# A change to a kernel

A Trainium2 kernel in Tile. Each change is traced through the code before it is run; then its result is given, and at the end why.

## The inputs

From the reference program:

~~~python
D_MODEL = 1024
BATCH = 1
SEQ = 1024
DEPTH = 1
GRID_W = 64
CTX_LEN = 256
EPS = 1e-6
SSD_HEADS = 16
SSD_HEAD_DIM = 64
SSD_INNER = SSD_HEADS * SSD_HEAD_DIM
SSD_GROUPS = 2
SSD_HPG = SSD_HEADS // SSD_GROUPS
SSD_STATE = 128
SSD_CONV = 3
SSD_CHUNK = 128
BC_WIDTH = SSD_GROUPS * SSD_STATE
XBC_WIDTH = SSD_INNER + 2 * BC_WIDTH
DA_HEADS = 4
DA_QK_DIM = 64
DA_V_DIM = 2 * DA_QK_DIM
DA_INNER = DA_HEADS * DA_V_DIM
Q_BLOCK = 128
ROPE_BASE = 10000.0
ROPE_AXIS_DIM = DA_QK_DIM // 2
MIX_WIDTH = SSD_INNER + DA_INNER
SPLITS = (SSD_INNER,
          SSD_INNER + XBC_WIDTH,
          SSD_INNER + XBC_WIDTH + 2 * SSD_HEADS,
          SSD_INNER + XBC_WIDTH + 2 * SSD_HEADS + DA_INNER,
          SSD_INNER + XBC_WIDTH + 2 * SSD_HEADS + 2 * DA_INNER)
IN_WIDTH = SPLITS[-1] + DA_INNER
D_FF = 2816
FFN_CONV = 3
kernel_name = 'hybrid_ssd_diffattn_dit_block'
F32 = jnp.float32
_first_inputs = setup_inputs
~~~

The reference program's inputs, by name, type and shape:

~~~text
x: float32 [1, 1024, 1024]
c: float32 [1, 1024]
ctx: float32 [1, 256, 1024]
c_ctx: float32 [1024]
w_mod: float32 [1, 1024, 6144]
b_mod: float32 [1, 6144]
norm1_g: float32 [1, 1024]
w_in: float32 [1, 1024, 4128]
conv_w: float32 [1, 3, 1536]
conv_b: float32 [1, 1536]
a_log: float32 [1, 2, 16]
dt_bias: float32 [1, 2, 16]
d_skip: float32 [1, 2, 16]
ssd_norm_g: float32 [1, 1024]
lam_q1: float32 [1, 64]
lam_k1: float32 [1, 64]
lam_q2: float32 [1, 64]
lam_k2: float32 [1, 64]
subln_g: float32 [1, 128]
w_out: float32 [1, 1536, 1024]
norm2_g: float32 [1, 1024]
w_up: float32 [1, 1024, 5632]
ffn_conv_w: float32 [1, 3, 2816]
ffn_conv_b: float32 [1, 2816]
w_down: float32 [1, 2816, 1024]
final_g: float32 [1024]
~~~

## The kernel

This version passes the check below. Parts that the changes do not touch are left out, as marked.

~~~python
import math
from contextlib import ExitStack
import numpy as np
import concourse.bass as bass
import concourse.tile as tile
from concourse import mybir
F32 = mybir.dt.float32
F32R = mybir.dt.float32r
AF = mybir.ActivationFunctionType
ALU = mybir.AluOpType
AX = mybir.AxisListType
PSUM = bass.MemoryType.PSUM
DRAM = bass.MemoryType.DRAM
P = 128
D = 1024
KT = D // P
SEQ = 1024
CTX = 256
TOK = SEQ + CTX
NT = TOK // P
CT = CTX // P
NL = SEQ // P
NH = 16
HD = 64
INNER = 1024
NG = 2
NS = 128
DA_H = 4
QK = 64
VD = 128
FF = 2816
NJ = FF // P
EPS = 1e-6
LAM_INIT = 0.8 - 0.6 * math.exp(-0.3 * 0)
GRID_W = 64
A_FILL = 0.9
ENG_B = "ppppdp"
ENG_R = "pdppdp"
LAG = 1
O_LO = "vvvv"
DG_ACT = (0, 1)
V_FIRST = 0
WM_AHEAD = 4
DEC_ACT = ()
TOK_LAG = 2
PP_BUFS = 2
VPS = 4
M_RATE = 1, 1, 1
WM_BUFS = 4
N_PRE = 4
LATE0 = 4
LATE_N = 8
F32_FROM = 2
WT_ENG = "aad"
AHEAD = 1
G_BUFS = 3
HB_BUFS = 2
Z_BUFS = 2
T_BUFS = 2
S_COST = 3.4
M_COST = 1.2
G_LONG = 3.3
G_A = 1.1
G_B = 2.3
N_EARLY = 2
E_B22 = "gvvv"
E_S1 = "vvvv"
E_T1 = "vvvv"
E_S3 = "vgvv"
E_S2 = "vvvv"
E_T2 = "vvvv"
E_T3 = "vvvv"
E_S4 = "gvvv"
E_T4 = "vgvv"
# ... lines 75 to 81 stand in the diff
D_LO = dict(B11="v", B12="v", B21="v", B22="v", T1="v", T2="v", T3="v", T4="v")
D_W = "ggggggg"
D_S = "gggg"
U_BUFS = 2
Y_STEP0 = 3
B_FILL = 1.1
U_X, U_B, U_C, U_Z, U_Q, U_K = 0, 8, 10, 12, 20, 24
def r32(ap):
    return ap.bitcast(F32)
class Prog:
    def __init__(self, tc, io, dbg=None):
        self.tc, self.nc, self.io, self.dbg = tc, tc.nc, io, dbg or {}
        self.pin = False
    def pool(self, es, name, bufs=1, side="left", space=None):
        kw = dict(name=name, bufs=bufs, reuse_waits="tile")
        if space is not None:
            kw["space"] = space
        if space is None:
            kw["side"] = side
        if space is DRAM:
            kw.pop("reuse_waits")
        return es.enter_context(self.tc.tile_pool(**kw))
    def stat_pool(self, es, name, bufs):
        p = self.pool(es, name, bufs, space=PSUM)
        return lambda n: p.tile([P, 512], F32, tag="st", name=n)
    def split(self, hi, lo, src, lo_eng=None):
        nc = self.nc
        nc.scalar.copy(hi, src)
        (lo_eng or nc.vector).tensor_tensor(out=lo, in0=src, in1=hi, op=ALU.subtract)
    def load_w(self, src, kt=KT, w=P, gain=None):
        nc, wp = self.nc, self.wp
        raw = wp.tile([P, kt, w], F32, tag="raw", bufs=self.w_raw, name="w_raw")
        hi = wp.tile([P, kt, w], F32R, tag="hi", bufs=self.w_split, name="w_hi")
        lo = wp.tile([P, kt, w], F32R, tag="lo", bufs=self.w_split, name="w_lo")
        nc.sync.dma_start(raw, src)
        if gain is not None:
            nc.gpsimd.tensor_tensor(out=raw, in0=raw, in1=gain.unsqueeze(2).broadcast_to([P, kt, w]), op=ALU.mult)
        self.split(hi, lo, raw, nc.gpsimd)
        return hi, lo
    def pe(self, ins):
        if self.pin:
            self.tc.keep_in_program_order(ins)
        return ins
    def mm(self, out, lhsT, rhs, start=True, stop=True):
        self.pe(self.nc.tensor.matmul(out, lhsT=lhsT, rhs=rhs, start=start, stop=stop))
    def mm3(self, out, lhs, rhs, first, last):
        self.mm(out, lhs[0], rhs[0], first, False)
        self.mm(out, lhs[1], rhs[0], False, False)
        self.mm(out, lhs[0], rhs[1], False, last)
    def dense(self, out, w, xhi, xlo, t0, n):
        kt = w[0].shape[1]
        for k in range(kt):
            self.mm3(out, (w[0][:, k, :], w[1][:, k, :]),
                     (xhi[:, k, t0:t0 + n], xlo[:, k, t0:t0 + n]), k == 0, k == kt - 1)
    def col_sums(self, sp, pp, src):
        *_, part = self.col_sum_steps(sp, pp, src, len(src))
        return part
    def col_sum_steps(self, sp, pp, src, n):
        nc = self.nc
        for i, s in enumerate(src):
            m = s.shape[-1]
            sq = sp.tile([P, 512], F32, name="sq", bufs=self.sq_bufs)
            nc.scalar.activation(sq[:, :m], s, AF.Square)
            yield
            if i == 0:
                ps = pp("cs_ps")
            j = i % 4
            self.pe(nc.tensor.matmul(ps[32 * j:32 * j + 32, :m], lhsT=self.ones[:, :32], rhs=sq[:, :m], start=i < 4,
                                     stop=i >= n - 4, tile_position=(0, 32 * j)))
        part = sp.tile([P, 512], F32, name="part", bufs=1)
        nc.scalar.copy(part[:, :m], ps[:, :m])
        yield part[:, :m]
    def col_rstd(self, sp, pp, part, n_feat, s0=None):
        nc = self.nc
        nb = part.shape[-1] // P
        ps = pp("cr_ps")
        rhs = self.inv32[:, 0:2] if s0 is None else self.gsel
        w = 2 if s0 is None else 4
        for b in range(nb):
            self.mm(ps[:, b * w:b * w + w], part[:, b * P:(b + 1) * P], rhs)
# ... lines 162 to 182 left out
        ps = pp("bc_ps")
        ps = ps[:, :nb * P]
        self.mm(ps, self.ones, dg[:, :nb, :].rearrange("p b t -> p (b t)"))
        return ps
    def rstd_steps(self, sp, pp, src, n, n_feat, out=None):
        for part in self.col_sum_steps(sp, pp, src, n):
            yield
        rs = self.col_rstd(sp, pp, part, n_feat)
# ... lines 191 to 200 left out
    def token_rstd(self, sp, pp, src, n_feat):
        *_, out = self.rstd_steps(sp, pp, src, len(src), n_feat)
        return out
    def build(self):
        with ExitStack() as es:
# ... lines 206 to 223 left out
            def ssd_rest():
                self.rest = True
                for _ in sd:
# ... lines 227 to 230 left out
    def run(self, at, filler, fill, drain):
        debt = 0.0
        for tile_no, gap in at:
            debt += fill * gap
            while debt > 0:
                cost = next(filler, None)
# ... lines 237 to 241 left out
    def consts(self, es):
# ... lines 243 to 248 left out
        def ld(name, shape, src=None, eng=None):
            t = cp.tile(shape, F32, name="c_" + name)
            (eng or nc.gpsimd).dma_start(t, io[name] if src is None else src)
# ... lines 252 to 255 left out
        self.masks = ld("masks", [P, 3, P], eng=nc.scalar)
# ... lines 257 to 271 left out
        self.gf = ld("gf", [P, KT])
# ... lines 273 to 319 left out
    def late_loads(self):
# ... lines 321 to 330 left out
        for i, n in enumerate(("lq1", "lk1", "lq2", "lk2")):
            nc.sync.dma_start(lamv[:, i, :], io[n].broadcast_to([P, QK]))
    def startup(self, es):
# ... lines 334 to 350 left out
        def load_x(t):
            for k in range(0, KT, 4):
                sl = (slice(None), slice(k, k + 4), slice(t * 512, (t + 1) * 512))
                nc.sync.dma_start(xl[sl], io["xT"][sl])
        parts = ((1, xc, hc, 0, CTX), (0, xl, hl, 0, 512), (0, xl, hl, 512, 512))
        srcs = [[x[:, k, t0:t0 + n] for k in range(KT)] for v, x, h, t0, n in parts]
        load_x(0)
        pms = []
        def mod_mm(g, k0, k1):
            if k0 == 0:
                pms.append(pp.tile([P, 256], F32, tag="m", name="pm"))
# ... lines 362 to 370 left out
        def mod(g):
# ... lines 372 to 376 left out
            for v in range(2):
# ... lines 378 to 383 left out
                ks = slice(4 * g, 4 * g + 4)
                nc.vector.scalar_tensor_tensor(out=self.amod[:, v, ks], in0=self.modc[:, v, 8 + 4 * g:12 + 4 * g],
                                               scalar=1.0, in1=self.g1[:, ks], op0=ALU.add, op1=ALU.mult)
        def scaled(i, rs):
            for k, xs in enumerate(srcs[i]):
                (nc.gpsimd if k % 3 == 2 else nc.vector).tensor_tensor(out=xs, in0=xs, in1=rs, op=ALU.mult)
        def modulated(g, i):
            v, x, (hi, lo), t0, n = parts[i]
            for k in range(4 * g, 4 * g + 4):
# ... lines 393 to 395 left out
                self.split(hi[:, k, t0:t0 + n], lo[:, k, t0:t0 + n], xa, nc.gpsimd if k % 2 else nc.vector)
# ... lines 397 to 434 left out
    def load_v(self, half):
        nc = self.nc
        raw = self.vwp.tile([P, KT, 272], F32, name="vraw", bufs=1)
        w = [self.vwp.tile([P, KT, 272], F32R, name=f"vw{i}", bufs=2) for i in range(2)]
        nc.sync.dma_start(raw, self.io["wV"][half])
        for k in range(0, KT, 4):
            self.split(w[0][:, k:k + 4, :], w[1][:, k:k + 4, :], raw[:, k:k + 4, :], nc.gpsimd)
        self.vws.append(w)
# ... lines 443 to 470 left out
    def inproj(self, es, e_wp):
# ... lines 472 to 474 left out
        with ExitStack() as e, ExitStack() as e_mp:
            mod_i = iter(range(32))
            def mods(n):
                for _, c in zip(range(n), mod_i):
# ... lines 479 to 491 left out
            with ExitStack() as e2:
# ... lines 493 to 495 left out
                for n, (half, i) in enumerate(order):
                    if n == 2 * n_early:
                        for _ in self.late:
# ... lines 499 to 510 left out
                    if LATE0 <= n < 2 * n_early:
                        for _ in range(LATE_N):
                            next(self.late, None)
# ... lines 514 to 517 left out
                    else:
                        self.split(*vst, pv[:, :256])
                    nc.vector.tensor_copy(dtt[:, half, i, :], pv[:, 256:272])
                    for s, v in enumerate(vst):
# ... lines 522 to 530 left out
            with ExitStack() as e2:
# ... lines 532 to 534 left out
                for pair in range(2):
                    for u0, ctx, dst in ((U_K, True, self.kd), (U_Q, False, self.qd)):
                        (ca, la), (cb, lb) = unit(u0 + 2 * pair, ctx), unit(u0 + 2 * pair + 1, ctx)
                        def put(ab, r, t0, n):
                            hi = rp.tile([P, 512], F32R, name="rhi", bufs=3)
                            lo = rp.tile([P, 512], F32R, name="rlo", bufs=3)
                            if ctx:
                                self.split(hi[:, :n], lo[:, :n], r)
# ... lines 543 to 546 left out
                            for s, t in ((0, hi), (1, lo)):
                                nc.sync.dma_start(r32(dst[pair, :, s, ab, :, t0:t0 + n]), r32(t[:, :n]))
# ... lines 549 to 552 left out
                        for t in range(2):
                            sl = slice(t * 512, (t + 1) * 512)
# ... lines 555 to 562 left out
                        if pair == 0 and ctx:
                            self.dt_prep(pp)
                        else:
                            for _ in range(4):
                                self.decay_prep(gp, *next(prep))
            for a in prep:
                self.decay_prep(gp, *a)
            with ExitStack() as e2:
# ... lines 571 to 585 left out
                for u in range(12):
# ... lines 587 to 591 left out
                    if ctx:
                        late.append((u, y))
# ... lines 594 to 663 left out
    def zproj(self, es):
        nc = self.nc
        zp = self.pool(es, "zp", 2, side="right")
        for u in range(KT):
            w = self.load_w(self.io["wU"][U_Z + u])
            for t in range(2):
                p = self.pm.tile([P, 512], F32, tag="mm", name="pz")
                sl = slice(t * 512, (t + 1) * 512)
# ... lines 672 to 681 left out
    def attention(self, es):
# ... lines 683 to 685 left out
        def load_head(h):
            pair, hh = divmod(h, 2)
            S, K = [], []
            for c in range(2):
                hc = 2 * hh + c
                s = ap.tile([P, SEQ], F32R, name="S")
                nc.sync.dma_start(r32(s), r32(self.qd[pair, hc].rearrange("a b r t -> (a b r) t")))
                k2 = []
                for part in range(2):
                    kt = ap.tile([P, TOK], F32R, name=f"K{part}")
                    for dup in range(2):
                        nc.sync.dma_start(r32(kt[dup * 64:(dup + 1) * 64, :]),
                                          r32(self.kd[pair, hc, part].rearrange("b r t -> (b r) t")))
                    k2.append(kt)
                S.append(s), K.append(k2)
            v = []
            for s in range(1 if h >= F32_FROM else 2):
                vt = ap.tile([P, NT, VD], F32R, name=f"V{s}")
                nc.sync.dma_start(r32(vt), r32(self.vd[h, s]))
                v.append(vt)
            return S, K, v
        def scores(n, c, st):
            h, qt = divmod(n, NL)
            S, K, _ = heads[h]
# ... lines 710 to 714 left out
            acc = self.s0[:, qt, h:h + 1] if c == 0 else st[:, 4:5]
            nc.vector.tensor_reduce(out=st[:, c:c + 1], in_=sc, axis=AX.X, op=ALU.max, negate=True)
            nc.scalar.activation(et, sc, AF.Exp, bias=st[:, c:c + 1], accum_out=acc)
# ... lines 718 to 725 left out
        def transpose(n, w, wt, gi):
# ... lines 727 to 735 left out
            else:
                self.split(hi, lo, tr[:, :m, :])
# ... lines 738 to 752 left out
        wt, done, prev = None, None, None
        for n in range(n_all + 2):
# ... lines 755 to 761 left out
            if done is not None:
                values(*done)
                done = None
# ... lines 765 to 773 left out
            if prev is not None:
                if m % 2 == 0:
                    wt = [[ap.tile([P, 4, 256], F32R, name=f"wt{s}", bufs=4) for s in range(2)] for _ in range(3)]
# ... lines 777 to 780 left out
                if m % 2 == 1:
                    done = (m, wt)
                yield n, G_A if long else G_B
            prev = (n, st, [e0, e1]) if n < n_all else None
    def ssd(self, es):
# ... lines 786 to 801 left out
        def state(d, i, prev, xw, bt):
# ... lines 803 to 805 left out
            for g in range(NG):
                sl = slice(g * 512, (g + 1) * 512)
# ... lines 808 to 831 left out
        def main(c, g):
            i, cs, ks = c + CT, slice(c * P, (c + 1) * P), slice(4 * g, 4 * g + 4)
# ... lines 834 to 848 left out
            def go():
                xg = slice(g * 512, (g + 1) * 512)
# ... lines 851 to 862 left out
                for d, st in ((0, self.Hf), (1, hb)):
# ... lines 864 to 871 left out
                    ts.append(t)
# ... lines 873 to 883 left out
                late.append((yg, zc, ks, cs, e[5]))
                yield M_COST * 0.85
                if len(late) > LAG:
                    yield from finish()
            return go
        def finish():
            yg, zc, ks, cs, e = late.pop(0)
            pt = self.pm.tile([P, 4, P], F32, tag="mm", name="yt")
            for q in range(4):
                self.pe(nc.tensor.transpose(pt[:, q, :], yg[:, q * P:(q + 1) * P], self.ident))
            if e is nc.gpsimd:
                y = sp.tile([P, 4, P], F32, name="yt")
                nc.scalar.copy(y, pt)
            else:
                y = pt
            e.tensor_tensor(out=zc, in0=y, in1=zc, op=ALU.mult)
            nc.sync.dma_start(self.yd[ks, :, cs].rearrange("k p t -> p k t"), zc)
            yield M_COST * 0.43
# ... lines 902 to 904 left out
        for c in range(NL):
            units += [(main, (c, 0)), (main, (c, 1))]
            if c < NL - 1:
                units.append((fwd, (c + CT, c)))
        ready = []
        for n in range(len(units) + AHEAD):
            if n < len(units):
# ... lines 912 to 914 left out
                ready.append(f(*a))
            if n >= AHEAD:
                yield from ready.pop(0)()
        while late:
            yield from finish()
    def mixffn(self, es, ssd_rest, e_pm):
        nc, io = self.nc, self.io
        sls = [slice(t * 512, (t + 1) * 512) for t in range(2)]
        e_o, e_p2, e_x1, e_mx, e_ysl, e_ysr, e_ffn, e_ep, e_tp1 = (ExitStack() for _ in range(9))
# ... lines 924 to 935 left out
        for t in range(2):
            yo = [yop.tile([P, DA_H, 512], F32R, name=f"yo{i}") for i in range(2)]
            rc = self.col_rstd(op, p2, self.col_sums(op, p2, os[t]), VD, self.s0[:, 4 * t:4 * t + 4, :])
            for h, o in enumerate(os[t]):
# ... lines 940 to 942 left out
                self.split(yo[0][:, h, :], yo[1][:, h, :], o, nc.gpsimd if O_LO[h] == "g" else None)
            yos.append(yo)
# ... lines 945 to 958 left out
        def step(gen, n=1):
            r = None
            for _ in range(n):
                r = next(gen, r)
            return r
# ... lines 964 to 968 left out
        for dt in range(KT):
            wa = self.load_w(io["wO"][dt][:, 8:12, :], kt=4)
            nc.sync.dma_start(x1[:, dt, :], io["xT"][:, dt, :])
            for t in range(2):
# ... lines 973 to 976 left out
                if 2 * dt + t >= Y_STEP0:
                    y0 = step(yp) or y0
        *_, y0 = [y0] + list(yp)
# ... lines 980 to 983 left out
        st = bank = lambda name: pu.tile([P, 512], F32, tag="b", name=name)
        tpool = [self.pool(es, "tp0", 4)]
        wp = self.pool(es, "wu")
        def operand(t):
            return [tpool[t].tile([P, 4, 512], F32R, tag="T", name=f"T{i}") for i in range(2)]
        def raw_w(src):
            raw = wp.tile([P, KT, P], F32, name="wraw", bufs=4)
            raw = raw[:, :src.shape[1], :]
            nc.sync.dma_start(raw, src)
            return raw
        def parts(src, lo_eng=None):
            kt = src.shape[1]
            hi, lo = (wp.tile([P, 4, P], F32R, name=n, bufs=3)[:, :kt, :] for n in ("whi", "wlo"))
            self.split(hi, lo, src, lo_eng or nc.gpsimd)
            return hi, lo
        def product(out, w, T, first, last):
            kt = w[0].shape[1]
            for k in range(kt):
                self.mm3(out, (w[0][:, k, :], w[1][:, k, :]), (T[0][:, k, :], T[1][:, k, :]),
                         first and k == 0, last and k == kt - 1)
        yp = y_prep(1, self.pool(e_ysl, "ysl"), st)
        def mix(t, ysr, each, half=lambda: None):
            ys, rs = ysr
            for dt in range(KT):
                raw = raw_w(io["wO"][dt][:, 0:8, :])
                p = bank("pb")
                for c in range(2):
                    ks = slice(4 * c, 4 * c + 4)
                    product(p, parts(raw[:, ks, :]), [y[:, ks, :] for y in ys], c == 0, c == 1)
# ... lines 1013 to 1024 left out
        def split_t(T, k, src, eng):
            self.split(T[0][:, k, :], T[1][:, k, :], src, eng)
# ... lines 1027 to 1029 left out
        got = {}
        def each0(dt):
            step(n2[0])
        def half0():
            got["y"] = step(yp) or got.get("y")
        def each1(dt):
            step(n2[1])
            if dt > 2:
                return
            rs = step(n2[0])
            if dt == 2:
                for T, k0 in ((B11, 0), (B21, 4)):
                    for k in range(4):
                        norm2(0, k0 + k, rs)
                        split_t(T, k, x1[:, k0 + k, sls[0]], nc.gpsimd if k % 2 else nc.vector)
        mix(0, y0, each0, half0)
        B11, B21 = operand(0), operand(0)
        mix(1, got["y"], each1)
        class Unit:
            def __init__(u, i0, n=2):
                u.i0, u.A, u.early = i0, [], False
                u.load(n)
            def load(u, n):
                u.A += [raw_w(io["wUp"][u.i0 + len(u.A) + i]) for i in range(n)]
            def sub(u, i, half):
                return u.A[i][:, 4 * half:4 * half + 4, :]
# ... lines 1056 to 1059 left out
            def mul(u, src, T, eng=None):
                ps = bank("pu")
                product(ps, parts(src, eng), T, True, True)
                return ps
            def p1(u, keep=False):
                ps = u.mul(u.sub(0, 0), B11)
                u.X = ep.tile([P, 512], F32, name="X1", bufs=N_EARLY) if keep else wp.tile([P, 512], F32, name="X", bufs=2)
                nc.scalar.copy(u.X, ps)
            def p2(u, keep=False):
                u.P2 = u.mul(u.sub(0, 1), B21)
# ... lines 1070 to 1076 left out
            def p356(u, which):
                we = lambda i: {"v": nc.vector, "g": nc.gpsimd}[E_W[i]] if u in first else None
                if which == 3:
                    u.S1 = u.sums(u.sub(1, 0), u.sub(1, 1), ALU.add)
                    u.S2 = u.sums(u.S1, u.sub(0, 0), ALU.subtract)
                    u.P3 = u.mul(u.sums(u.sub(0, 1), u.S2, ALU.subtract), B22, we(0))
# ... lines 1083 to 1117 left out
        step(n2[1])
        first[0].p2()
        step(n2[1])
        first[1].p1()
        rs = step(n2[1])
# ... lines 1123 to 1125 left out
        for u in early:
            u.p1(True)
            u.p2(True)
            u.A = []
# ... lines 1130 to 1133 left out
        tpool.append(self.pool(e_tp1, "tp1", 10))
        T1, T2, T3, B22, T4 = (operand(1) for _ in range(5))
        b11, b12, b21, b22 = ([x1[:, k0 + k, sls[t]] for k in range(4)] for k0, t in ((0, 0), (0, 1), (4, 0), (4, 1)))
        def sub(out, a, b, e):
            eng[e].tensor_tensor(out=out, in0=a, in1=b, op=ALU.subtract)
        eng = {"v": nc.vector, "g": nc.gpsimd}
        for k in range(4):
            norm2(1, 4 + k, rs)
            split_t(B22, k, b22[k], eng[E_B22[k]])
        for u in first:
            u.p356(3)
        for k in range(4):
            norm2(1, k, rs)
            sub(b11[k], b12[k], b11[k], E_S1[k])
            split_t(T1, k, b11[k], eng[E_T1[k]])
        for u in first:
            u.p356(5)
        for k in range(4):
            sub(b12[k], b22[k], b12[k], E_S3[k])
            sub(b22[k], b22[k], b11[k], E_S2[k])
            split_t(T2, k, b22[k], eng[E_T2[k]])
        for u in first:
            u.p356(6)
        for k in range(4):
            split_t(T3, k, b12[k], eng[E_T3[k]])
            sub(b21[k], b21[k], b22[k], E_S4[k])
            split_t(T4, k, b21[k], eng[E_T4[k]])
# ... lines 1161 to 1163 left out
        for j in range(0, NJ, 2):
            gate, val = first if j == 0 else (early + [Unit(i0) for i0 in (NJ + 2, 2)[N_EARLY:]]) if j == 2 else (Unit(NJ + j), Unit(j))
            for u in (gate, val):
                u.load(2 - len(u.A))
# ... lines 1168 to 1184 left out
        self.down(es, tpool, wp, bank, raw_w, parts, product)
    def gated(self, gp, p, b11, b12, b21, b22):
        nc = self.nc
        T = gp.tile([P, 4, 512], F32, tag="gt", name="T")
        for i, (a, b) in enumerate(((b12, b11), (b22, T[:, 0, :]), (b22, b12), (b21, T[:, 1, :]))):
            {"v": nc.vector, "g": nc.gpsimd}[U_T[i]].tensor_tensor(out=T[:, i, :], in0=a, in1=b, op=ALU.subtract)
        for i, b in enumerate((b11, b12, b21, b22)):
            if i != 1 or p >= NJ // 2 - D_BLOCKS[-1]:
                nc.sync.dma_start(self.gf_d[p, i], b)
        nc.sync.dma_start(self.gf_d[p, 4:8].rearrange("t p f -> p t f"), T)
    def down(self, es, tpool, wp, bank, raw_w, parts, product):
        nc, io = self.nc, self.io
        sls = [slice(t * 512, (t + 1) * 512) for t in range(2)]
        cuts = slice(0, 256), slice(256, 512)
        eng = {"v": nc.vector, "g": nc.gpsimd}
        xp = self.pool(es, "xp", 8, side="right")
        td = self.pool(es, "td", 14)
        class Tmp:
            def tile(_, shape, dt, name, bufs=None):
                if shape[-1] < P:
                    return small.tile(shape, dt, name=name, bufs=2)
                return wp.tile(shape, dt, tag="S", name=name, bufs=S_BUFS)
        small = self.pool(es, "sml")
        fp = Tmp()
        x = [[None] * 4 for t in range(2)]
        def load_x(u):
            for t in range(2):
                x[t][u] = xp.tile([P, 2, 512], F32, name="xf")
                nc.sync.dma_start(x[t][u], self.x1d[2 * u:2 * u + 2].rearrange("k p t -> p k t")[:, :, sls[t]])
        class Block:
            def __init__(u, k0, n):
                u.k0, u.n, u.raw, u.T = k0, n, {}, {}
            def stage(u, name):
                r = u.raw[name] = tpool[0].tile([P, 4, 512], F32, tag="T", name="stg")[:, :u.n, :]
                o = ("B11", "B12", "B21", "B22", "T1", "T2", "T3", "T4").index(name)
                p = u.k0 // 2
                nc.sync.dma_start(r, self.gf_d[p:p + u.n, o].rearrange("k p f -> p k f"))
            def make(u, name):
                T = u.T[name] = [td.tile([P, 3, 512], F32R, tag="T", name=f"T{i}")[:, :u.n, :] for i in range(2)]
                r = u.raw.pop(name)
                for i in range(0, u.n, D_CH):
                    c = slice(i, min(i + D_CH, u.n))
                    self.split(T[0][:, c, :], T[1][:, c, :], r[:, c, :], eng[D_LO[name]])
        def sums(in0, in1, op, e):
            n = in0.shape[1]
            t = wp.tile([P, 4, P], F32, tag="S", name="S", bufs=S_BUFS)[:, :n, :]
            eng[e].tensor_tensor(out=t, in0=in0, in1=in1, op=op)
            return t
        def acc(dt, t, ps, c=slice(0, 512)):
            o = x[t][dt // 2][:, dt % 2, c]
            nc.vector.scalar_tensor_tensor(out=o, in0=ps, scalar=self.gate5[:, dt:dt + 1], in1=o, op0=ALU.mult, op1=ALU.add)
        def weights(blk, u):
            return [raw_w(io["wD"][2 * u + i][:, blk.k0:blk.k0 + 2 * blk.n, :]) for i in range(2)]
        def unit(blk, u, A):
            a11, a12, a21, a22 = (A[i][:, h::2, :] for i in range(2) for h in range(2))
            T, d0, d1 = blk.T, 2 * u, 2 * u + 1
            def mul(w, e, name):
                ps = bank("pd")
                product(ps, parts(w, eng[e]), T[name], True, True)
                return ps
            p = mul(a11, D_W[0], "B11")
            X = wp.tile([P, 512], F32, name="X", bufs=2)
            nc.scalar.copy(X, p)
            acc(d0, 0, p)
            yield
            acc(d0, 0, mul(a12, D_W[1], "B21"))
            s1 = sums(a21, a22, ALU.add, D_S[0])
            yield
            p = mul(s1, D_W[2], "T1")
            acc(d0, 1, p)
            acc(d1, 1, p)
            s2 = sums(s1, a11, ALU.subtract, D_S[1])
            yield
            p = mul(s2, D_W[3], "T2")
            u2 = add("U2", p, X)
            acc(d0, 1, u2)
            s4 = sums(a12, s2, ALU.subtract, D_S[2])
            yield
            acc(d0, 1, mul(s4, D_W[4], "B22"))
            s3 = sums(a11, a21, ALU.subtract, D_S[3])
            yield
            u3 = add("U3", mul(s3, D_W[5], "T3"), u2)
            acc(d1, 1, u3)
            acc(d1, 0, u3)
            yield
            acc(d1, 0, mul(a22, D_W[6], "T4"))
            yield
        def add(name, ps, sb):
            o = small.tile([P, 512], F32, name=name)
            nc.vector.tensor_tensor(out=o, in0=ps, in1=sb, op=ALU.add)
            return o
# ... lines 1276 to 1298 stand in the diff
            k0 += 2 * n
        stages = [(b, n) for b in blocks for n in ORDER] + [(blocks[-1], "B12")]
        makes = list(stages)
        def make():
            b, n = makes.pop(0)
            b.make(n)
            if stages:
                b, n = stages.pop(0)
                b.stage(n)
        for _ in range(4):
            b, n = stages.pop(0)
            b.stage(n)
            if not stages or len(makes) - len(stages) == 1:
                A = weights(blocks[0], 0)
                load_x(0)
        for _ in range(7 - D_LAG):
            make()
        due = []
# ... lines 1317 to 1371 stand in the diff
    k = w.shape[0] // P
    return w.reshape(k, P, w.shape[1])[:, :, cols].transpose(1, 0, 2)
def _rope_tables():
    inv = np.power(np.float32(10000.0), -np.arange(0, 32, 2, dtype=np.float32) / np.float32(32)).astype(np.float32)
    row = np.repeat(np.arange(SEQ // GRID_W), GRID_W).astype(np.float32)
    col = np.tile(np.arange(GRID_W), SEQ // GRID_W).astype(np.float32)
    ang = np.concatenate([(row[:, None] * inv).T, (col[:, None] * inv).T])
    ang = np.tile(ang, (4, 1))
    return np.ascontiguousarray(np.stack([np.cos(ang), np.sin(ang)], axis=1).astype(np.float32))
def layouts(i):
    g = lambda n: np.asarray(i[n])
    w_in = g("w_in")[0]
    cols = []
    for base, n in ((1024, 8), (2048, 2), (2304, 2), (0, 8)):
        for u in range(n):
            cols.append(base + u * P + np.arange(P))
    for base in (2592, 3104):
        for pair in range(2):
            for half in range(2):
                c = [base + (2 * pair + hh) * 128 + m * 64 + ax * 32 + half * 16 + np.arange(16)
                     for hh in range(2) for m in range(2) for ax in range(2)]
                cols.append(np.concatenate(c))
    a = {}
    a["wU"] = np.stack([_units(w_in, c) for c in cols])
    a["wV"] = np.stack([_units(w_in, np.concatenate([3616 + 256 * h + np.arange(256), 2560 + 16 * h + np.arange(16)]))
                        for h in range(2)])
    w_mod = g("w_mod")[0]
    a["wmA"] = w_mod[:, :2048].reshape(KT, P, 2, 2, 512).transpose(3, 0, 1, 2, 4).reshape(2, KT, P, D)
    a["wmB"] = w_mod[:, 2048:].T.reshape(32, P, D)
    w_out = g("w_out")[0]
    a["wO"] = np.stack([_units(w_out, d * P + np.arange(P)) for d in range(KT)])
    w_up = g("w_up")[0]
    a["wUp"] = np.stack([_units(w_up, d * P + np.arange(P)) for d in range(2 * NJ)])
    w_down = g("w_down")[0]
    a["wD"] = np.stack([_units(w_down, d * P + np.arange(P)) for d in range(KT)])
    a["xT"] = g("x")[0].T.reshape(KT, P, SEQ).transpose(1, 0, 2)
    a["ctxT"] = g("ctx")[0].T.reshape(KT, P, CTX).transpose(1, 0, 2)
    a["c_col"] = _col(g("c")[0], KT)
    a["cctx_col"] = _col(g("c_ctx"), KT)
    a["c_row"] = g("c")
    a["bmod"] = _col(g("b_mod")[0], 48)
    a["g1"], a["g2"], a["gf"] = _col(g("norm1_g")[0], KT), _col(g("norm2_g")[0], KT), _col(g("final_g"), KT)
    a["gs"] = _col(g("ssd_norm_g")[0], KT)
    a["subg"] = _col(g("subln_g")[0], 1)
    a["convw"] = g("conv_w")[0].reshape(3, 12, P).transpose(2, 0, 1)
    a["convb"] = _col(g("conv_b")[0], 12)
    a["fcw"] = g("ffn_conv_w")[0].reshape(3, NJ, P).transpose(2, 0, 1)
    a["fcb"] = _col(g("ffn_conv_b")[0], NJ)
    a["alog"] = g("a_log")[0].reshape(1, 32)
    a["dtb"] = g("dt_bias")[0].reshape(1, 32)
    a["dskp"] = g("d_skip")[0][None]
    for n, s in (("lq1", "lam_q1"), ("lk1", "lam_k1"), ("lq2", "lam_q2"), ("lk2", "lam_k2")):
        a[n] = g(s)
    s = np.arange(P)
    a["masks"] = np.stack([np.eye(P), s[:, None] <= s[None, :], s[:, None] >= s[None, :]], axis=1).astype(np.float32)
    a["rope"] = _rope_tables()
    return {k: np.ascontiguousarray(v) for k, v in a.items()}
def kernel(**inputs):
    import concourse.bacc as bacc
    from concourse.bass_utils import run_bass_kernel_spmd
    arrays = layouts(inputs)
    nc = bacc.Bacc("TRN2", target_bir_lowering=False, num_devices=1)
    io = {n: nc.dram_tensor(n, a.shape, mybir.dt.from_np(a.dtype), kind="ExternalInput").ap() for n, a in arrays.items()}
    io["outT"] = nc.dram_tensor("outT", (KT, P, SEQ), F32, kind="ExternalOutput").ap()
    with tile.TileContext(nc, schedule_with_timeline_sim=True) as tc:
        Prog(tc, io).build()
    r = run_bass_kernel_spmd(nc, [arrays], core_ids=[0])
    out = np.asarray(r.results[0]["outT"]).reshape(D, SEQ)
    return np.ascontiguousarray(out.T).reshape(1, SEQ, D)
~~~

## The check

Each version is built for the chip and then run in the instruction-level simulator with its race detector on. The run must end, and the outputs must be finite and agree with the reference within bounds. A version can fail by a data race, a semaphore race, a deadlock, NaN or inf, wrong values, a read of memory that it has not written, or a refusal by the build. The simulator fills memory that was never written with NaN and refuses most reads of bytes that still belong to an earlier tile. Tile gives a tile its slot at its first write; tiles of one tag take their slots in the order in which the code first writes them, while other ready work may be reordered; a deadlock over slots is found when the kernel is built. The race detector takes semaphore waits and drains, with what follows from them, as order. Queue order serves between TensorE's matmuls and transposes, except in the row-tile case below; on another engine it does not order a compute instruction's write after an earlier compute instruction's read, whatever the distance. It also counts as data races, when nothing orders them, two engines on one PSUM bank and 32-partition quadrant, reads included; two matmuls from different row tiles of one tiling mode into one bank and quadrant; and two Pool instructions in which different Q7 cores both read or both write the same 16 partitions, the cores being counted from each operand's start partition. A wait on an engine's compute instruction covers its earlier compute instructions. Most reads of SBUF or PSUM bytes last written under another tensor's name are refused, padding included.

## Change 1, to the kernel above

~~~diff
--- before.py
+++ after.py
@@ -75,7 +75,10 @@
 E_W = "ggv"
 FIRST_GAP = 12.0
 S_BUFS = 6
-D_BLOCKS = 3, 3, 3, 2
+D_BLOCKS = 3, 3, 2, 3
+D_PLAIN = 2
+D_WP = "gv"
+FIN = "vvvvvvvv", "aaaaaaaa", "vvvvvvvv"
 D_LAG = 2
 D_CH = 1
 U_T = "vvvv"
@@ -1276,23 +1279,30 @@
         ORDER = "B11", "B21", "T1", "T2", "B22", "T3", "T4"
         xs = [], [], []
         rsd = [self.rstd_steps(fp, bank, iter(v), KT, D, o) for v, o in zip(xs, (None, None, False))]
-        got = [None] * 3
-        def step(i, n=1):
-            for _ in range(n):
-                got[i] = next(rsd[i], got[i])
-        def finish(i):
-            t, c = ((0, slice(0, 512)), (1, cuts[0]), (1, cuts[1]))[i]
+        got, done = [None] * 3, [0] * 3
+        part = [(0, slice(0, 512)), (1, cuts[0]), (1, cuts[1])]
+        def step(j):
+            if done[j] < min(len(xs[j]), KT) or len(xs[j]) == KT and done[j] < KT + 3:
+                got[j] = next(rsd[j], got[j])
+                done[j] += 1
+                if done[j] == KT + 3:
+                    finish(j)
+        def finish(j):
+            t, c = part[j]
             for k in range(KT):
                 o = x[t][k // 2][:, k % 2, c]
-                if i == 1:
+                if FIN[j][k] == "a":
                     nc.scalar.mul(o, o, self.gf[:, k:k + 1])
-                    nc.gpsimd.tensor_tensor(out=o, in0=o, in1=got[i], op=ALU.mult)
+                    nc.gpsimd.tensor_tensor(out=o, in0=o, in1=got[j], op=ALU.mult)
                 else:
-                    nc.vector.scalar_tensor_tensor(out=o, in0=o, scalar=self.gf[:, k:k + 1], in1=got[i],
+                    nc.vector.scalar_tensor_tensor(out=o, in0=o, scalar=self.gf[:, k:k + 1], in1=got[j],
                                                    op0=ALU.mult, op1=ALU.mult)
                 if k % 2:
                     dst = io["outT"][k - 1:k + 1].rearrange("k p t -> p k t")
                     nc.sync.dma_start(dst[:, :, sls[t]][:, :, c], x[t][k // 2][:, :, c])
+        def ready(dt, j):
+            t, c = part[j]
+            xs[j].append(x[t][dt // 2][:, dt % 2, c])
         blocks, k0 = [], 0
         for n in D_BLOCKS:
             blocks.append(Block(k0, n))
@@ -1317,55 +1327,41 @@
         seq = [(b, u) for b in range(len(blocks)) for u in range(4)]
         for n, (b, u) in enumerate(seq):
             blk, final = blocks[b], b == len(blocks) - 1
-            if final and u == 3:
+            if final and u == 4 - D_PLAIN:
                 break
             nxt = weights(blocks[seq[n + 1][0]], seq[n + 1][1]) if n + 1 < len(seq) else None
             if b == 0 and u < 3:
                 load_x(u + 1)
             for i, _ in enumerate(unit(blk, u, A)):
-                if b == 0 and u == 0 and i < D_LAG:
+                if (b == 0 and u == 0 and i < D_LAG or u == 3 and i >= D_LAG or b and u == 0 and i < D_LAG or
+                        final and u == 3 - D_PLAIN and i == 2 + D_LAG):
                     make()
-                if u == 3 and i >= D_LAG or b and u == 0 and i < D_LAG or final and u == 2 and i == 2 + D_LAG:
-                    make()
-                if final and u and i in (2, 4):
+                if final and u and i in (1, 2, 4, 5):
                     for j in range(3):
                         step(j)
             if final:
-                for k in (2 * u, 2 * u + 1):
-                    for t, c, v in ((0, slice(0, 512), xs[0]), (1, cuts[0], xs[1]), (1, cuts[1], xs[2])):
-                        v.append(x[t][u][:, k % 2, c])
+                for j in range(3):
+                    ready(2 * u, j), ready(2 * u + 1, j)
             A = nxt
-        T = blk.T
-        w = [parts(a, eng[D_W[0]]) for a in A]
-        pair = lambda name, c: [t[:, :, c] for t in T[name]]
-        full = slice(0, 512)
-        def plain(i, t, c, between=lambda: None):
-            ps = bank("pd")[:, c]
-            for h, names in enumerate((("B11", "B12"), ("B21", "B22"))):
-                product(ps, [v[:, h::2, :] for v in w[i]], pair(names[t], c), h == 0, h == 1)
-                between()
-            acc(6 + i, t, ps, c)
-        xq = lambda i, t, c: x[t][3][:, i, c]
-        plain(0, 0, full, lambda: [step(j) for j in range(3)])
-        xs[0].append(xq(0, 0, full))
-        plain(1, 0, full)
-        step(0)
-        xs[0].append(xq(1, 0, full))
-        plain(0, 1, full, lambda: step(0))
-        for v, c in zip(xs[1:], cuts):
-            v.append(xq(0, 1, c))
-        step(1), step(2)
-        plain(1, 1, cuts[0], lambda: step(0))
-        step(0)
-        finish(0)
-        xs[1].append(xq(1, 1, cuts[0]))
-        step(1)
-        plain(1, 1, cuts[1], lambda: step(1))
-        step(1)
-        finish(1)
-        xs[2].append(xq(1, 1, cuts[1]))
-        step(2, 5)
-        finish(2)
+        raws = A + [a for v in range(u + 1, 4) for a in weights(blk, v)]
+        ws = {}
+        for j, (t, c) in enumerate(part):
+            for i, raw in enumerate(raws):
+                dt = 2 * u + i
+                ps = bank("pd")[:, c]
+                if j == 0:
+                    w = [td.tile([P, 2 * blk.n, P], F32R, tag="T", name=f"T{i}") for i in range(2)]
+                    self.split(*w, raw, eng[D_WP[i % 2]])
+                    ws[i] = w
+                for h, names in enumerate((("B11", "B12"), ("B21", "B22"))):
+                    product(ps, [v[:, h::2, :] for v in ws[i]], [v[:, :, c] for v in blk.T[names[t]]], h == 0, h == 1)
+                    for q in range(j + 1):
+                        step(q)
+                acc(dt, t, ps, c)
+                ready(dt, j)
+        while done[0] < KT + 3 or done[1] < KT + 3 or done[2] < KT + 3:
+            for j in range(3):
+                step(j)
 def _col(a, n):
     return np.ascontiguousarray(np.asarray(a).reshape(n, P).T)
 def _units(w, cols):
~~~

### Trace

1. The diff, hunk by hunk.
 - Constants: `D_BLOCKS` becomes 3, 3, 2, 3; `D_PLAIN = 2`, `D_WP = "gv"` and `FIN` are new. These set block sizes, plain units, split engines and finish engines.
 - Steps: `step(i, n)` becomes a guarded `step(j)` with `done` counters that calls `finish(j)`; `ready` appends to `xs`. These touch `x`, the `rsd` generators and the banks of tag "b".
 - Loop: the break moves from u == 3 to u == 2 in the final block, with changed `make()` and `step` points.
 - Tail: the split weights of the plain units move from `parts` (`wp`, tags whi/wlo, 3 slots each) into `td`, tag "T". All four stay in `ws` across three passes over `part`.

2. Blocks. `k0 += 2 * n` gives k0 = 0, 6, 12, 16, so p covers 0-2, 3-5, 6-7, 8-10, eleven pairs, which is NJ/2. Is B12 stored for the final block? `gated` stores i == 1 when `p >= NJ // 2 - D_BLOCKS[-1]`, that is p >= 8. The final block starts at `u.k0 // 2` = 8, so its B12 bytes are written under the name `gf_d`. That closes.

3. Count of `make()`. `stages` holds 4*7 + 1 = 29 entries.
 - Before the loop, `range(7 - D_LAG)` makes 5. In block 0, u = 0, i < 2 adds 2, making 7.
 - `unit` has 7 yields, i = 0 to 6. For blocks 0, 1, 2, u == 3 with i >= 2 adds 5 each, and for blocks 1, 2, 3, u == 0 with i < 2 adds 2 each: 21.
 - Total 28, then the last clause, `final and u == 3 - D_PLAIN and i == 2 + D_LAG`, fires at u = 1, i = 4 and makes B12. `makes.pop(0)` reaches exactly 29, so it never runs short, and B12 is written before the tail.

4. Slots of `td` up to there. `td = self.pool(es, "td", 14)`, and each `make` takes two tiles of tag "T". The seven names of the final block fill 14. Can B12 get two slots at u = 1, i = 4? By then T1 has been read at `mul(s1, D_W[2], "T1")` (before yield 2) and T2 before yield 3. Unit 1 is the last Strassen unit of this block, so both names are past their last reader in the program. Four slots come free for B12's two. This closes.

5. `step` counts. `col_sum_steps` with n = 8 yields once per source and once for `part`, giving 9; `rstd_steps` yields for each. Its later lines are left out. The removed code stepped generator 2 by 2 + 2 in units 1 and 2, then 1, 1 and 5, a total of 11, which equals KT + 3. The guard `done[j] < min(len(xs[j]), KT)` never asks for a source not yet appended. Past 8, it demands `len(xs[j]) == KT`. The ninth `next` runs the last matmul and the copy. That is consistent.

6. Does `finish(j)` run before the sums are complete? It fires only at `done[j] == KT + 3`, after all eight `acc` results have been appended. For j = 0 it rewrites only the t = 0 tiles, while passes 1 and 2 write t = 1. `finish(1)` and `finish(2)` touch disjoint `cuts`. In `FIN`, "a" uses `nc.scalar.mul` and then a Pool multiply with `got[j]`. If `got[1]` were a PSUM view the Pool would be illegal, but the removed code used the Pool on `got[1]` with the same second generator, whose `out` is None. `got[0]` and `got[2]` stay with the vector engine. That closes.

7. Raw weights. At final u = 1, `nxt` loads u = 2, so after the break `A` holds the two raws of u = 2. The raws of unit 1 finish inside unit 1, so the last two can be loaded. No cycle here.

8. New operands. `td.tile([P, 2 * blk.n, P])` is 6*128 = 768 F32R elements, inside the slot maximum 3*512 = 1536. `self.split(*w, raw, eng[...])` writes hi by the scalar engine and lo by Pool or vector, all SBUF. `v[:, h::2, :]` gives 3 k-rows, matching `blk.T[...]` with n = 3. Comprehension variables do not leak into `i`. Shapes are legal.

9. Slots of `td` in the tail: how many tiles must be alive together? In pass j = 0 (t = 0), `names[t]` picks B11 and B21; in passes 1 and 2 (t = 1) it picks B12 and B22. So all four names, 8 tiles, are needed at or after the start of pass 0. Each raw adds two tiles, and `ws[i]` is read again in j = 1 and j = 2.
 - i = 0: 8 + 2 = 10.
 - i = 1: 12.
 - i = 2: 14, the whole pool. T1, T2, T3 and T4 have all been released by unit 1's products for these to fit.
 - i = 3: 16 needed, 14 exist.

10. Can anything free two slots before `ws[3]` is first written?
 - B11 and B21 have their last reader in `product(...)` of j = 0, i = 3, whose left operand is `ws[3]` itself.
 - B12 and B22 are read in j = 1 and j = 2. The matmuls reading `ws[0]`, `ws[1]` and `ws[2]` there could only help after j = 2.
 - Could pass 1 or 2 for i = 0 to 2 be reordered ahead, so that `ws[0]` ends early? The readers of `ws[0]` in passes 1 and 2 feed `bank("pd")` tiles of tag "b". Those are first written in code order, and the bank for j = 0, i = 3 precedes them. That bank's first matmul needs `ws[3]`, so no reader in j = 1 can start first.
 - Could B12 be written late instead? Same-tag tiles are first written in code order, and B12 comes before every `ws` tile.

11. Is the number of slots larger than printed? The tile call gives no `bufs`, so the pool's 14 applies, and no diff line touches it. Slot size does not matter: a smaller tile still takes one of the tag's slots. Thus the split writing `ws[3]` waits for a slot whose release waits for a matmul that reads `ws[3]`.

12. Remaining places, briefly. `load_x(u + 1)` still covers u = 1 to 3 in block 0. `acc(dt, t, ps, c)` uses `o` with dt = 4 to 7, all loaded. The three `cs_ps` tiles share tag "b" with `pd`; the bank count is left out, so nothing is concluded from it. The sums for u = 0 and 1 are appended before the tail by `ready(2 * u, j)`.

13. Weighing. The counts, shapes and finish order hold. The 16 live tiles in 14 slots of `td` form a cycle on every schedule and are met when the build hands out slots, before any simulation. The forecast is a deadlock over tag "T", found at the first write of the fourth weight's tiles.

Verdict before the run: it deadlocks (chance of passing: 4 in 100).

### Result

The version deadlocked.

~~~text
DeadlockException: Deadlock detected!
Tile T0_14163 (needed by I-14165, InstTensorCopy from kernel.py::112) is waiting for a slot of tag 'T' of pool 'td' (bufs=14); all of that tag's slots are held by T0_13677, T0_13703, T0_13774, T0_14033, T0_14079, T0_14109, T0_14136, T1_13678, T1_13704, T1_13775, T1_14034, T1_14080, T1_14110, T1_14137.
If the tiles on a line above must be live at the same time, raise bufs= for their tag or give some of them another tag.
  line 1432, in kernel: with tile.TileContext(nc, schedule_with_timeline_sim=True) as tc:
~~~

## Trying a fix

Steps 9 to 11 found this. Tile T0_14163 is the hi half of the fourth `ws` pair. The 14 listed holders, seven T0 and seven T1, are the pairs of B11, B21, B12, B22 and `ws[0]` to `ws[2]`, filling `td` (bufs=14).

~~~diff
--- before.py
+++ after.py
@@ -1351,5 +1351,6 @@
                 ps = bank("pd")[:, c]
                 if j == 0:
-                    w = [td.tile([P, 2 * blk.n, P], F32R, tag="T", name=f"T{i}") for i in range(2)]
+                    wpool = td if i < 3 else tpool[0]
+                    w = [wpool.tile([P, 2 * blk.n, P], F32R, tag="T", name=f"T{i}") for i in range(2)]
                     self.split(*w, raw, eng[D_WP[i % 2]])
                     ws[i] = w
~~~

The tail now asks `td` for exactly 14 live tiles. The fourth pair takes two of the four slots of `tp0`, whose stages are all consumed once the 29th `make()` has run. 768 elements fit its 2048-element slot, so no space is added. The remaining risk is a fault the deadlock hid: banks of tag "b" or temporaries of tag "S", whose uses partly lie in left-out lines, under the new order of steps. Chance of passing: 85 in 100.

The patched version passed the check.

The run confirms that the build gets past the slots of tag `T` and that the simulator finds the values right; it was not run on a chip. The patch cures the fault for the check and keeps all four weights split once across three passes. It gives up only where one pair is held. `i < 3` is written as a number, so a larger `D_PLAIN` would need a new count.

## Why change 1 failed

The rule is a count: at the first write of any tile of a tag, that tile and the tag's earlier tiles whose last readers wait on that write must fit its `bufs`. Before the change the tail split its weights through `parts`, into tags of `wp`, so `td` had to hold only the 8 tiles of B11, B12, B21 and B22.

On a chip. The build stops while the instructions are being ordered, so no program exists and nothing reaches a chip.

The trace in hindsight. Steps 9 and 10 decided it.

Step 5 is false in one number: "then 1, 1 and 5, a total of 11". The removed code stepped generator 2 four times in units 1 and 2, twice through the `plain(0, 0, full, ...)` callback, once by `step(1), step(2)` and five times by `step(2, 5)`: 12. Generator 1 got 11, which equals `KT + 3`; that 11 also serves for generator 2, whose `out` is False, does not follow from the removed code.

Step 5 rested partly on left-out lines of `rstd_steps`, and step 12 left the bank count open. The patched version keeps both and passed, which settles these for the simulator.

To carry over. When a change moves operands into an existing tag and keeps them across several passes, take each new first write in turn. Count that tile and the tag's earlier tiles whose last readers wait on the write, directly or through other work (the first-write order of another tag, for one), and compare the total with the tag's `bufs`. An earlier tile whose last reader can run without that write only makes the write wait.
